# A change to a kernel

A Trainium2 kernel in raw Bass. Each change is traced through the code before it is run; then its result is given, and at the end why.

## The inputs

From the reference program:

~~~python
D_MODEL = 1024
BATCH = 1
SEQ = 256
DEPTH = 2
NORM_EPS = 1e-6
GLA_HEADS = 4
GLA_DV = D_MODEL // 8
GLA_DK = GLA_DV // 2
GLA_LOWRANK = 16
GLA_TAU = 16.0
GLA_CHUNK = 64
NSA_HEADS = 8
NSA_KV_GROUPS = 2
NSA_HEAD_DIM = D_MODEL // 16
CMP_BLOCK = 32
CMP_STRIDE = 16
CMP_HIDDEN = 4 * NSA_HEAD_DIM
SEL_BLOCK = 64
N_SELECT = 8
WINDOW = 512
Q_BLOCK = 128
D_INNER = 2 * D_MODEL
SSM_HEAD_DIM = 64
SSM_HEADS = D_INNER // SSM_HEAD_DIM
SSM_GROUPS = 4
SSM_STATE = 128
CONV_K = 4
SSM_CHUNK = 64
CONV_CH = D_INNER + 2 * SSM_GROUPS * SSM_STATE
FFN_DENSE = ((8 * D_MODEL // 3 + 127) // 128) * 128
N_EXPERTS = 8
TOP_K = 2
FFN_EXPERT = 7 * D_MODEL // 2
N_EVEN = (DEPTH + 1) // 2
N_ODD = DEPTH // 2
HYB_SPLITS = (GLA_HEADS * GLA_DK, GLA_HEADS * GLA_DK, GLA_HEADS * GLA_DV, GLA_LOWRANK, GLA_HEADS * GLA_DV,
              NSA_HEADS * NSA_HEAD_DIM, 6 * NSA_KV_GROUPS * NSA_HEAD_DIM, 3 * NSA_HEADS)
HYB_IN = sum(HYB_SPLITS)
SSM_SPLITS = (D_INNER, CONV_CH, SSM_HEADS)
def setup_inputs(seed=0):
    out = dict(first_inputs(seed))
    for name, value in second_inputs(seed + 1).items():
        if name != "x":
            out[name + "_2"] = value
    return out
def setup_inputs(seed=0):
    import zlib
    import numpy as np
    out = dict(_drawn_inputs(seed))
    spreads = {}
    factors = {'gla_gk_bias': 5.545,
     'nsa_cmp_pe': 5.256,
     'dense_mod_b': 2.887,
     'ssm_conv_b': 4.995,
     'ssm_d': 3.194,
     'moe_mod_b': 2.681,
     'gdn_norm_g_2': 8.0,
     'ffn_conv_b_2': 8.0}
    for name, (base, spread) in spreads.items():
        noise = np.random.default_rng([zlib.crc32(name.encode()), seed]).standard_normal(out[name].shape)
        drawn = base * np.exp(spread * noise) if base else spread * noise
        out[name] = __import__('jax').numpy.asarray(drawn.astype(out[name].dtype))
    for name, factor in factors.items():
        out[name] = (out[name] * factor).astype(out[name].dtype)
    return out
~~~

## The kernel

This version passes the check below. Parts that the changes do not touch are left out, as marked.

~~~python
import numpy as np
import concourse.bass as bass
from concourse import mybir
from concourse.alu_op_type import AluOpType as ALU
from contextlib import ExitStack, contextmanager
F32 = mybir.dt.float32
R32 = mybir.dt.float32r
AF = mybir.ActivationFunctionType
AX = mybir.AxisListType
D = 1024
T = 256
KC = 8
# ... lines 13 to 70 left out
        self.value, self.place, self.left = {}, {}, {}
# ... lines 72 to 74 left out
    def up(self, event=None):
        self.n += self.by
        if event is not None:
            self.book.value[self.name, event] = self.n
        return self.sem, self.by
    def mark(self, event):
        self.book.value[self.name, event] = self.n
    def at(self, event):
        if self.book.counting:
            return self.sem, self.book.value.get((self.name, event), 1)
        return self.sem, self.book.value[self.name, event]
    def now(self):
        return self.sem, self.n
class Done:
    def then_inc(self, *sem):
        return self
DONE = Done()
NOTHING = (None, 0)
class Engine:
    def __init__(self, e):
        self.e, self.passed = e, {}
    def wait_ge(self, sem, n):
        if n > self.passed.get(sem, 0):
            self.passed[sem] = n
            if self.e:
                self.e.wait_ge(sem, n)
# ... lines 101 to 105 left out
    def activation(self, o, i, f, **kw):
        return self.e.activation(o, i, f, **kw) if self.e else DONE
    def table(self):
        return self.e.preload_act_table_set("natural_log_exp_and_others") if self.e else DONE
    def tensor_tensor(self, o, a, b, op):
        return self.e.tensor_tensor(o, a, b, op) if self.e else DONE
# ... lines 112 to 115 left out
    def scalar_tensor_tensor(self, o, a, s, b, op0, op1):
        return self.e.scalar_tensor_tensor(o, a, s, b, op0, op1) if self.e else DONE
    def tensor_copy(self, o, i):
        return self.e.tensor_copy(o, i) if self.e else DONE
    def tensor_reduce(self, o, i, op, negate=False):
        return self.e.tensor_reduce(o, i, AX.X, op, negate=negate) if self.e else DONE
    def reciprocal(self, o, i):
        return self.e.reciprocal(o, i) if self.e else DONE
# ... lines 124 to 158 left out
        self.now = [None] * len(self.tensors)
# ... lines 160 to 165 left out
        self.now[i] = key
        self.book.place[self.name, key] = i
# ... lines 168 to 184 left out
def bc(ap, axis, n):
    a = ap.unsqueeze(axis)
    s = list(a.shape)
    s[axis] = n
    return a.to_broadcast(s)
# ... lines 190 to 200 left out
    for _ in gen:
# ... lines 202 to 243 left out
    def place(self, u):
        return u.home() if u.home else self.slots.of(u.key)
# ... lines 246 to 323 left out
    def put(self, at, name, shape, dt=F32):
# ... lines 325 to 378 left out
        ps = c.banks.take((S.name, "turned", n))
# ... lines 380 to 396 left out
        ps = c.psum.of((S.name, "turned", n))
# ... lines 398 to 400 left out
def modulated_low(c, e, S, hT, hTl, h):
    for j in range(4 * h, 4 * h + 4):
        _, _, k, hs, x = modulated_piece(c, j)
# ... lines 404 to 416 left out
        ps = c.psum.of((S.name, "turned", n))
# ... lines 418 to 426 left out
        ps = c.psum.of((S.name, "turned", n))
# ... lines 428 to 433 left out
        ps = c.psum.of((S.name, "turned", n))
# ... lines 435 to 500 left out
def first(c):
# ... lines 502 to 521 left out
    cols, count = {}, {}
    for block, ps in parts.items():
        count[block] = sum(s.shape[0] for _, s in ps)
        cols[block] = c.sb("v_" + block, [128, count[block]])
        at = 0
# ... lines 527 to 529 left out
    now, later = ("c", "a", "m"), ("b", "g0", "f0", "h0", "g1", "f1", "h1")
# ... lines 531 to 563 left out
        at = 0
        for _, s in parts[b]:
# ... lines 566 to 575 left out
        ps = pool.take(("cols", b))
# ... lines 577 to 582 left out
        ps = c.psum.of(("cols", b))
        e.wait_ge(*S.t.at(("cols", b)))
        e.tensor_copy(cols[b][:, :], ps.t[:, 0:count[b]]).then_inc(*S.v.up(("cols", b)))
        c.psum.leave(("cols", b), S.v)
    def column_sums(e, sig, acc, ready, name, part, pool, ready4=NOTHING):
        ps = pool.take(("mod", name, part))
# ... lines 589 to 598 left out
        ps = c.psum.of(("mod", name, part))
# ... lines 600 to 753 left out
def hybrid(c):
# ... lines 755 to 762 left out
    mix = c.sb("mix", [128, 2, D], ph)
# ... lines 764 to 780 left out
    vs = c.sb("vs", [128, 8], ph)
# ... lines 782 to 849 left out
        for hf in range(2):
# ... lines 851 to 856 left out
        ps = bk1.take(("hyb_vb", j))
        e.wait_ge(*ps.was)
        e.wait_ge(*a.at(("vT", j)))
        for hf in range(2):
# ... lines 861 to 863 left out
        ps = c.psum.of(("hyb_vb", j))
# ... lines 865 to 883 left out
        ps = bk1.take(("hyb_tile", n))
# ... lines 885 to 914 left out
        ps = c.psum.of(("hyb_tile", n))
# ... lines 916 to 940 left out
        ps = None if R <= n < QK or V <= n < Q else c.psum.of(("hyb_tile", n))
# ... lines 942 to 1055 left out
    def gla_vector(e, n):
# ... lines 1057 to 1113 left out
        elif n == NORM:
            og3 = Og[:, :, :, :].rearrange("p h a v -> p (h a) v")
# ... lines 1116 to 1119 left out
            e.tensor_reduce(vs[:, :], sq, ALU.add).then_inc(*v.up())
            e.wait_ge(*v.now())
            e.tensor_scalar(vs[:, :], vs[:, :], 1.0 / 128, ALU.mult, EPS, ALU.add).then_inc(*v.up("gla_var"))
            e.wait_ge(*a.at("gla_rst"))
            e.tensor_tensor(og3, og3, bc(vs[:, :], 2, 128), ALU.mult).then_inc(*v.up())
            e.wait_ge(*v.now())
            e.tensor_tensor(og3, og3, bc(onr[:, :], 1, 8), ALU.mult).then_inc(*v.up())
            e.wait_ge(*v.now())
            e.wait_ge(*a.at(("r", 1)))
            e.tensor_tensor(mix[:, :, 0:512], Og[:, :, :, :].rearrange("p h a v -> p h (a v)"), rs[:, :, :], ALU.mult).then_inc(*v.up("gla"))
# ... lines 1130 to 1144 left out
        for _ in range(3):
# ... lines 1146 to 1154 left out
        ps = bkc.take("nsa_kcT")
# ... lines 1156 to 1163 left out
        ps = bkc.take("nsa_vct")
# ... lines 1165 to 1170 left out
    def compressed_scalar(e):
# ... lines 1172 to 1178 left out
        e.activation(hz[:, :, :], hy[:, :, :], AF.Exp, scale=-2.0 * 0.7978845608028654).then_inc(*a.up("gelu"))
        for _ in range(6):
            yield
    def compressed_vector(e):
        for j in range(2):
# ... lines 1184 to 1186 left out
            for gi in range(2):
                r = KCm[j][:, gi, 0:254]
                r2 = bass.AP(tensor=r.tensor, offset=r.offset, ap=[list(r.ap)[0], [2, 16], [16, 15]])
                e.tensor_tensor(x[:, :, gi, :], r2, bc(pe2[:, j, :], 2, 15), ALU.add).then_inc(*v.up(("xk", j)))
# ... lines 1191 to 1202 left out
        e.reciprocal(z, z).then_inc(*v.up())
# ... lines 1204 to 1206 left out
        for _ in range(3):
# ... lines 1208 to 1215 left out
        ps = c.psum.of("nsa_kcT")
# ... lines 1217 to 1220 left out
        for i in range(2):
            e.wait_ge(*v.at(("hid", 1)))
            e.tensor_copy(hrep[:, i, :, :].rearrange("p (g r) n -> p g r n", r=4), bc(hid[:, 1, i, :, :], 2, 4)).then_inc(*v.up("hrep"))
        ps = c.psum.of("nsa_vct")
# ... lines 1225 to 1229 left out
        e.tensor_tensor(vbd[:, :, :], bc(vct[:, :], 1, 8), bc(K["blockdiag"][:, :], 2, 64), ALU.mult).then_inc(*v.up("vbd"))
# ... lines 1231 to 1248 left out
        ps = bkc.take(("nsa_pc", hf))
# ... lines 1250 to 1253 left out
        ps = bkc.take(("nsa_oc", hf))
# ... lines 1255 to 1259 left out
    def blocks_scalar(e, hf):
        Sc = small[hf][0]
        for _ in range(2):
            yield
        e.wait_ge(*v.at(("Sc", hf)))
        e.activation(Sc[:, :, :], Sc[:, :, :], AF.Exp).then_inc(*a.up(("Sc", hf)))
        for _ in range(2):
            yield
    def blocks_vector(e, hf):
# ... lines 1269 to 1283 left out
        e.tensor_reduce(mxc[:, :], Sc, ALU.max, negate=True).then_inc(*v.up())
# ... lines 1285 to 1287 left out
        e.tensor_tensor(Sc, Sc, bc(mxc[:, :], 2, 16), ALU.add).then_inc(*v.up(("Sc", hf)))
# ... lines 1289 to 1293 left out
        e.reciprocal(smc[:, :], smc[:, :]).then_inc(*v.up())
# ... lines 1295 to 1297 left out
        ps = c.psum.of(("nsa_pc", hf))
# ... lines 1299 to 1302 left out
        ps = c.psum.of(("nsa_oc", hf))
        e.wait_ge(*v.at(("facc", hf)))
        e.wait_ge(*t.at(("oc", hf)))
        e.tensor_tensor(nb[0][:, hf, :].rearrange("p (a d) -> p a d", d=64), ps.t[:, :].rearrange("p (a d) -> p a d", d=64), bc(facc[:, :], 2, 64), ALU.mult).then_inc(*v.up(("nb0", hf)))
        c.psum.leave(("nsa_oc", hf), v)
        yield
    def branch_tensor(e, br):
# ... lines 1310 to 1312 left out
        for hf in range(2):
            qs = slice(hf * 128, hf * 128 + 128)
            nk = (hf + 1) * 128
# ... lines 1316 to 1345 left out
    def branch_scalar(e, br):
        S_, PT_, mx_, sm_ = Sb[br], PTb[br], mxb[br], smb[br]
        for hf in range(2):
            nk = (hf + 1) * 128
            for gi in range(2):
# ... lines 1351 to 1354 left out
                for hd in range(gi * 4, gi * 4 + 4):
                    e.activation(S_[:, hd, 0:nk], S_[:, hd, 0:nk], AF.Exp, bias=mx_[:, hd:hd + 1], accum_out=sm_[:, hd:hd + 1]).then_inc(*a.up(("p", br, hf, hd)))
            for hd in range(0, 8, 2):
                if hd % 4:
# ... lines 1359 to 1362 left out
                    e.activation(PT_[:, hd:hd + 2, 0:hf + 1, :], ps.t[:, 0:2 * nk].rearrange("p (a k q) -> p a k q", a=2, q=128), AF.Copy).then_inc(*a.up(("PT", br, hf)))
# ... lines 1364 to 1366 left out
    def branch_vector(e, br):
# ... lines 1368 to 1370 left out
        for hf in range(2):
            nk = (hf + 1) * 128
            per = 512 // nk
            for gi in range(2):
                for j0 in range(0, 4, per):
# ... lines 1376 to 1379 left out
                    for j in range(j0, j0 + per):
                        hd = gi * 4 + j
                        e.scalar_tensor_tensor(S_[:, hd, 0:nk], K["dist"][:, 256 - nk:256], -SLOPE[hd], ps.t[:, (j - j0) * nk:(j - j0 + 1) * nk], ALU.mult, ALU.add).then_inc(*v.up())
                    c.psum.leave(("nsa_s", br, hf, gi, j0), v)
                e.wait_ge(*v.now())
                e.tensor_reduce(mx_[:, gi * 4:gi * 4 + 4], S_[:, gi * 4:gi * 4 + 4, 0:nk], ALU.max, negate=True).then_inc(*v.up(("max", br, hf, gi)))
                yield
            e.wait_ge(*a.at(("p", br, hf, 7)))
            e.reciprocal(sm_[:, :], sm_[:, :]).then_inc(*v.up())
# ... lines 1389 to 1391 left out
            for hd in range(0, 8, 2):
                if not hd % 4:
# ... lines 1394 to 1397 left out
                    e.tensor_copy(PT_[:, hd:hd + 2, 0:hf + 1, :], ps.t[:, 0:2 * nk].rearrange("p (a k q) -> p a k q", a=2, q=128)).then_inc(*v.up(("PT", br, hf)))
# ... lines 1399 to 1404 left out
            e.tensor_tensor(dst[:, hf, :].rearrange("p (a d) -> p a d", d=64), ps.t[:, :].rearrange("p (a d) -> p a d", d=64), bc(fac_[:, :], 2, 64), ALU.mult).then_inc(*v.up(("branch", br, hf)))
            c.psum.leave(("nsa_o", br, hf), v)
            yield
    def mix_tensor(e, ks):
        for k in ks:
            ps = bt.take(("hyb_mT", k))
            e.wait_ge(*ps.was)
            for h in range(2):
                e.wait_ge(*v.at("gla" if k < 4 else ("mix", h)))
# ... lines 1414 to 1467 left out
    def vector(e):
# ... lines 1469 to 1488 left out
        for hf in range(2):
# ... lines 1490 to 1492 left out
            e.tensor_tensor(o, o, nb[0][:, hf, :], ALU.add).then_inc(*v.up(("mix", hf)))
# ... lines 1494 to 1532 left out
    before = c.hyb
# ... lines 1534 to 1641 left out
def mamba(c):
    io, K, X, xn, vec, ones, gates = c.io, c.K, c.X, c.xn, c.vec, c.ones, c.gates
    before = c.dense
# ... lines 1645 to 1665 left out
    def place(n, *what):
        AT.setdefault(n, []).append(what)
# ... lines 1668 to 1703 left out
    cv = [gates[1][:, i * T:(i + 1) * T] for i in range(3)]
# ... lines 1705 to 1738 left out
        ps = bx.take(("ssm", n))
# ... lines 1740 to 1746 left out
    def tile_scalar(e, n):
        what, r = tiles[n]
        if what == "dt":
# ... lines 1750 to 1753 left out
            e.activation(daT[:, :], daT[:, :], AF.Exp, scale=-1.0).then_inc(*a.up())
            e.wait_ge(*a.now())
            e.activation(daT[:, :], daT[:, :], AF.Ln, bias=1.0).then_inc(*a.up("softplus"))
            e.activation(dcol[:, 2:3], dcol[:, 1:2], AF.Exp).then_inc(*a.up("a"))
            return
        ps = c.psum.of(("ssm", n))
        e.wait_ge(*t.at(("tile", n)))
        if what == "x":
            k = convs.index(r)
            e.wait_ge(*(a.at(("xT", convs[k - 3])) if k > 2 else v.at(("HT", 7))))
            e.activation(cv_of[r], ps.t[:, 0:256], AF.Identity, scale=cw[:, 72 + r:73 + r], bias=cb[:, r:r + 1]).then_inc(*a.up(("conv", r)))
# ... lines 1765 to 1772 left out
        ps = c.psum.of(("ssm", n))
# ... lines 1774 to 1797 left out
    def part_tensor(e, what, i):
        if what == "cols":
# ... lines 1800 to 1806 left out
            m.then_inc(*t.up("cols"))
# ... lines 1808 to 1828 left out
        if what == "y":
# ... lines 1830 to 1832 left out
            e.wait_ge(*v.at(("decays", i)))
# ... lines 1834 to 1845 left out
    def part_scalar(e, what, i):
# ... lines 1847 to 1851 left out
        if what == "exp":
# ... lines 1853 to 1855 left out
            e.activation(E, E, AF.Exp).then_inc(*a.up(("exp", i)))
# ... lines 1857 to 1861 left out
        if what == "rst":
# ... lines 1863 to 1867 left out
            e.activation(x, x, AF.Exp, scale=-0.5).then_inc(*a.up(("rst_g", i)))
# ... lines 1869 to 1872 left out
    def part_vector(e, what, i):
        if what == "cols":
            ps = c.psum.of("ssm_cols")
            e.wait_ge(*t.at("cols"))
            e.tensor_copy(dtc[:, :, :].rearrange("p a b -> p (a b)"), ps.t[:, 0:64]).then_inc(*v.up())
            e.tensor_copy(cmc[:, :, :].rearrange("p a b -> p (a b)"), ps.t[:, 64:128]).then_inc(*v.up("cols"))
# ... lines 1879 to 1887 left out
        if what == "rows":
            E = EB[i % 2]
            e.wait_ge(*v.at("cols"))
# ... lines 1891 to 1900 left out
        if what == "decays":
            E = EB[i % 2]
            e.wait_ge(*a.at(("exp", i)))
            e.wait_ge(*v.at(("CB", i // 2)))
            for k, hd in heads(i):
                for part, cs in ((0, slice(0, 256)), (1, slice(256, 384))):
                    e.scalar_tensor_tensor(E[:, k, cs], E[:, k, cs], dtc[:, part, hd:hd + 1], CB[:, hd // 8, cs], ALU.mult, ALU.mult).then_inc(*v.up(("decays", i)))
# ... lines 1908 to 1993 left out
def experts(c):
    io, K, X, xn, ones, gates = c.io, c.K, c.X, c.xn, c.ones, c.gates
    before = c.mamba
# ... lines 1997 to 2036 left out
    def at(n):
        return n // PER, n % PER
# ... lines 2039 to 2105 left out
        ps = ubanks.take((S.name, "hT", x, j))
# ... lines 2107 to 2112 left out
        ps = c.psum.of((S.name, "hT", x, j))
# ... lines 2114 to 2120 left out
        ps = c.psum.of((S.name, "hT", x, j))
# ... lines 2122 to 2125 left out
        for hf in range(2):
# ... lines 2127 to 2134 left out
        for hf in range(2):
# ... lines 2136 to 2261 left out
        ps = c.banks.take("moe_logits")
# ... lines 2263 to 2266 left out
        for hf in range(2):
# ... lines 2268 to 2270 left out
        ps = c.banks.take("moe_pos")
# ... lines 2272 to 2279 left out
    def routed_scalar(e):
        e.wait_ge(*M.v.at("L"))
        e.activation(L[:, :, :], L[:, :, :], AF.Exp).then_inc(*M.a.up("L"))
        for s in range(6):
            gather_scalar(e, M, 0, 0, s)
    def routed_vector(e):
        v = M.v
        ps = c.psum.of("moe_logits")
# ... lines 2288 to 2293 left out
        for hf in range(2):
            lj, le = bc(L[:, hf, :], 1, 8), bc(L[:, hf, :], 2, 8)
# ... lines 2296 to 2300 left out
        e.tensor_tensor(p1, p1, bc(K["tie"][:, :], 1, 2), ALU.mult).then_inc(*v.up("tied"))
        e.wait_ge(*v.at("max"))
        e.tensor_tensor(L[:, :, :], L[:, :, :], bc(e1_[:, :], 2, 8), ALU.subtract).then_inc(*v.up("L"))
# ... lines 2304 to 2309 left out
        ps = c.psum.of("moe_pos")
# ... lines 2311 to 2325 left out
        e.reciprocal(e1_[:, :], e1_[:, :]).then_inc(*v.up())
        e.wait_ge(*v.now())
        e.tensor_tensor(gt[:, :, :], gt[:, :, :], bc(e1_[:, :], 2, 8), ALU.mult).then_inc(*v.up("gate"))
# ... lines 2329 to 2338 left out
    def gpsimd(e):
        before.wait_for(e, "end")
        e.dma_start(rw[:, :, :], io["moe_router"][0].rearrange("(k p) e -> p k e", p=128)).then_inc(*router_landed.up("router"))
        e.dma_start(fn[:, :], io["final_norm"].partition_broadcast(128)).then_inc(*norm_landed.up("norm"))
        M.g.mark("end")
        again.g.mark("end")
    def turned_half(e, S, sig, dve):
        e.wait_ge(*c.side.v.at(("mod", "moe", "cols")))
        for n in ((0, 2) if dve else (1, 3)):
# ... lines 2348 to 2351 left out
            for k in range(4):
# ... lines 2353 to 2355 left out
                else:
                    e.activation(o, i, AF.Identity, scale=s1[:, k0 + k:k0 + k + 1], bias=s2[:, k0 + k:k0 + k + 1]).then_inc(*sig.up(("HT", n)))
# ... lines 2358 to 2385 left out
    def vector(e):
# ... lines 2387 to 2402 left out
        e.wait_ge(*norm_landed.at("norm"))
# ... lines 2404 to 2410 left out
def layer(c, l):
    io, K, X, xn, ones, vec = c.io, c.K, c.X, c.xn, c.ones, c.vec
    before = c.again if l == 0 else c.layer0
# ... lines 2414 to 2425 left out
    def at(kb, name, shape, dt=F32):
        return c.put(B + kb, f"{name}{l}", shape, dt)
    hcol, gnr = c.put(8.375 + l / 16, f"hcol{l}", [64, 4]), c.put(8.625, f"gnr{l}", [128, 128])
    FUh, FUl = at(0, "uh_ffn_", [128, 3, 2048], R32), at(24, "ul_ffn_", [128, 3, 2048], R32)
    hF, hFl = at(48, "HTf", [128, KC, T], R32), at(56, "HTlf", [128, KC, T], R32)
    fTh, fTl = at(64, "fhTh", [128, 22, T], R32), at(86, "fhTl", [128, 22, T], R32)
    cg, cu = [at(108 + i, f"cg{i}_", [128, T]) for i in range(3)], [at(111 + i, f"cu{i}_", [128, T]) for i in range(3)]
    Uh, Ul = at(0, "uh_in_", [128, 3, 1024], R32), at(24, "ul_in_", [128, 3, 1024], R32)
    hT, hTl = at(48, "HTm", [128, KC, T], R32), at(56, "HTlm", [128, KC, T], R32)
    cv, rt = [at(12 + i, f"gcv{i}_", [128, T]) for i in range(3)], [at(15 + i, f"rt{i}_", [128, T]) for i in range(3)]
    ga, gc = at(18, "ga", [64, T]), at(19, "gc", [4, T])
    PT = at(12, "PTm", [128, 8, 2, 128])
    zsl, vbt = at(20, "zsl", [128, 2, 512]), at(36, "vbt", [128, 2, 512])
    levels, cmask, perm = at(40, "levels", [128, 896]), at(43.5, "cmask", [128, 128]), at(44, "perm", [128, 128])
    cos, sin, reset = at(44.5, "cos", [128, T]), at(45.5, "sin", [128, T]), at(46.5, "reset", [128, T])
    Xi, Ci, AAb, P = [at(64 + 4 * i, n, [128, 8, 128]) for i, n in enumerate(("Xi", "Ci", "AAb", "P"))]
    qr, qk = at(80, "qr", [128, 8, T]), at(88, "qk", [128, 12, T])
    kd, S1 = at(100, "kd", [128, 4, 128]), at(102, "S1", [128, 4, 128])
    Xt, DT = at(104, "Xt", [128, 8, 128]), at(108, "DT", [128, 8, 128])
# ... lines 2445 to 2451 stand in the diff
    units = [Unit(("ab", l), (KC, 8), slice(0, KC), slice(0, 8), True)]
    tiles = [("ab", 0)]
    for what, i in (("conv", 1), ("qk", 0), ("conv", 0), ("qk", 1), ("conv", 2)):
        units += column_units((what, l, i), 512, 128)
# ... lines 2456 to 2460 left out
    unit_of = {m: n for n, m in enumerate(tiles)}
    convs = [r for what, r in tiles if what == "conv"]
    cv_of = {r: cv[k % 3] for k, r in enumerate(convs)}
# ... lines 2464 to 2468 left out
    FU = Units(S, "ffn", up_units + down_units(("ffn", l), 22), 2048, buffers=(FUh, FUl))
    EARLY, OUT_EARLY, FFN_EARLY, LEAD = 2, 3, 3, 2
    AT = {}
    def place(n, *what):
# ... lines 2473 to 2494 stand in the diff
            place(SOLVE + 2 * n + 1, "px", n)
    for r in range(8):
        place(unit_of["qk", r] + 1, "rotate", r)
    place(11, "square", 0)
    place(13, "last_conv", 3)
    place(13, "square", 1)
    for j in range(2):
        place(14, "norm", j)
# ... lines 2503 to 2523 stand in the diff
    LAST = max(AT) + 1
    bx, bsolve, batt = c.pool(range(3)), c.pool(range(3, 6)), c.pool(range(6, 8))
    gcw = vec[f"gconv{l}"]
    w01, w2_, wb = vec[f"fconv{l}"], vec[f"fconv2{l}"], vec[f"fconvb{l}"]
# ... lines 2528 to 2530 left out
    def sync(e):
# ... lines 2532 to 2534 left out
        for what, i in (("conv", 1), ("qk", 0), ("conv", 0), ("qk", 1), ("conv", 2)):
            c.columns(e, (what, l, i), Wl, (2056 if what == "qk" else 0) + i * 512, 512)
# ... lines 2537 to 2542 left out
    def gpsimd(e):
# ... lines 2544 to 2549 left out
        for i, n in enumerate(("gdn_dt_bias_2", "gdn_a_log_2")):
# ... lines 2551 to 2553 left out
        e.dma_start(gnr[:, :], io["gdn_norm_g_2"][l].partition_broadcast(128)).then_inc(*tables_landed.up("tables"))
# ... lines 2555 to 2557 left out
        e.wait_ge(*v.at(("attended", 1)))
        for i, n in enumerate(("ln1_g_2", "ln1_b_2")):
            e.dma_start(lnr[:, i, :], io[n][l].partition_broadcast(128)).then_inc(*rows_landed.up("rows"))
        e.wait_ge(*v.at(("X", 1)))
        for i, n in enumerate(("ln2_g_2", "ln2_b_2")):
# ... lines 2563 to 2589 left out
    def active(e, r):
        e.wait_ge(*v.at(("conv", r)))
        e.activation(qk[:, r, :], cv_of[r][:, :], AF.Silu).then_inc(*a.up(("qk", r)))
    def tile_scalar(e, n):
        what, r = tiles[n]
        if what == "conv":
# ... lines 2596 to 2598 left out
            if k > 2:
                e.wait_ge(*a.at(("qk", convs[k - 3])))
# ... lines 2601 to 2603 left out
        elif what == "qk":
# ... lines 2605 to 2618 left out
        ps = c.psum.of(key(what, r))
# ... lines 2620 to 2627 left out
    idb = bc(K["ident"][:, :], 1, 4)
    def four_tensor(e, pool, what, left, right):
        ps = pool.take(key(what))
# ... lines 2631 to 2634 left out
    def part_tensor(e, what, *i):
        i = i[0] if len(i) == 1 else i
        if what == "cols":
            ps = batt.take(key("cols"))
# ... lines 2639 to 2642 left out
            m.then_inc(*t.up("cols"))
        if what == "decay":
            ps = batt.take(key("decay", i))
            e.wait_ge(*ps.was)
            e.matmul(ps.t[:, 0:256], K["ident"][0:64, i:i + 1].to_broadcast([64, 128]), gb[:, :])
            e.matmul(ps.t[:, 256:512], K["ident"][0:64, 32 + i:33 + i].to_broadcast([64, 128]), gb[:, :]).then_inc(*t.up(("decay", i)))
        if what == "norm":
            ps = bsolve.take(key("norm", i))
# ... lines 2651 to 2654 left out
            m.then_inc(*t.up(("norm", i)))
        if what == "aa":
            s = slice(i * 128, (i + 1) * 128)
            e.wait_ge(*v.at(("qn", 3)))
            four_tensor(e, batt, ("aa", i), lambda k: qk[:, 4 + k, s], lambda k: qk[:, 4 + k, s])
        if what == "att":
            s = slice(i * 128, (i + 1) * 128)
            e.wait_ge(*v.at(("qn", 1)))
            four_tensor(e, batt, ("att", i), lambda k: qk[:, 4 + k, s], lambda k: qk[:, k, s])
        if what == "kd":
            ps = batt.take(key("kd"))
            e.wait_ge(*ps.was)
            e.wait_ge(*v.at(("qn", 3)))
            for k in range(4):
                m = e.transpose(ps.t[:, k * 128:(k + 1) * 128], qk[:, 4 + k, 0:128], K["ident"])
            m.then_inc(*t.up("kd"))
        if what == "values":
            ps = batt.take(key("vtm", i))
            e.wait_ge(*ps.was)
            e.wait_ge(*a.at(("qk", 11)))
            for k in range(4):
                m = e.transpose(ps.t[:, k * 128:(k + 1) * 128], qk[:, 8 + k, i * 128:(i + 1) * 128], K["ident"])
# ... lines 2677 to 2700 left out
        if what == "s1":
            e.wait_ge(*v.at("u0"))
            e.wait_ge(*v.at("kd"))
            four_tensor(e, bsolve, "s1", lambda k: kd[:, k, :], lambda k: UU[:, 0, k, :])
# ... lines 2705 to 2707 left out
        if what == "ks":
            e.wait_ge(*v.at("s1"))
            four_tensor(e, bsolve, "ks", lambda k: qk[:, 4 + k, 128:256], lambda k: S1[:, k, :])
# ... lines 2711 to 2714 left out
        if what == "qs":
            four_tensor(e, bsolve, "qs", lambda k: qk[:, k, 128:256], lambda k: S1[:, k, :])
# ... lines 2717 to 2720 left out
        if what == "scores":
            hf, gi, j0 = i
            nk = (hf + 1) * 128
# ... lines 2724 to 2726 left out
            for j in range(j0, j0 + 512 // nk):
                m = e.matmul(ps.t[:, (j - j0) * nk:(j - j0 + 1) * nk], qr[gi * 64:gi * 64 + 64, j, hf * 128:(hf + 1) * 128], qr[gi * 64:gi * 64 + 64, 4 + j, 0:nk])
            m.then_inc(*t.up(("s", hf, gi, j0)))
        if what == "p":
# ... lines 2731 to 2734 left out
            for j in range(2):
                for k in range(hf + 1):
                    m = e.transpose(ps.t[:, (j * (hf + 1) + k) * 128:(j * (hf + 1) + k + 1) * 128], Sm[:, hd + j, k * 128:(k + 1) * 128], K["ident"])
            m.then_inc(*t.up(("p", hf, hd)))
        if what == "attended":
# ... lines 2740 to 2748 left out
    def part_scalar(e, what, *i):
        i = i[0] if len(i) == 1 else i
        if what == "ab":
            e.table()
# ... lines 2753 to 2755 left out
            e.activation(ga[32:36, :], ps.t[0:4, 256:512], AF.Exp, scale=-1.0).then_inc(*a.up("ab"))
# ... lines 2757 to 2759 left out
            e.activation(gc[:, :], gc[:, :], AF.Exp, scale=-1.0).then_inc(*a.up())
            e.wait_ge(*a.now())
            e.activation(gc[:, :], gc[:, :], AF.Ln, bias=1.0).then_inc(*a.up("softplus"))
            e.wait_ge(*columns_landed.at("columns"))
            e.activation(hcol[0:4, 2:3], hcol[0:4, 1:2], AF.Exp).then_inc(*a.up("decay"))
        if what == "last_conv":
            active(e, i)
# ... lines 2767 to 2773 stand in the diff
            e.wait_ge(*a.now())
            e.activation(x, x, AF.Exp, scale=-0.5).then_inc(*a.up(("scaled", i)))
        if what == "decays":
            e.wait_ge(*v.at(("decay", 3)))
            e.activation(DT[:, :, :], DT[:, :, :], AF.Exp).then_inc(*a.up("DT"))
            e.activation(eg[:, :].rearrange("p (h a) -> p h a", h=2), col[:, :, 0:4], AF.Exp).then_inc(*a.up("eg"))
# ... lines 2780 to 2788 left out
            e.wait_ge(*t.at("o0"))
            e.activation(flat(Og[:, 0, :, :]), ps.t[:, :], AF.Copy).then_inc(*a.up("o0"))
            c.psum.leave(key("o0"), a)
# ... lines 2792 to 2801 stand in the diff
            e.wait_ge(*t.at(("p", hf, hd)))
            if hf:
                e.wait_ge(*t.at(("o", 0)))
            e.activation(PT[:, hd:hd + 2, 0:hf + 1, :], ps.t[:, 0:256 * (hf + 1)].rearrange("p (a k q) -> p a k q", a=2, q=128), AF.Copy).then_inc(*a.up(("PT", hf)))
            c.psum.leave(key("p", hf, hd), a)
        if what == "normed":
            e.table()
            e.wait_ge(*v.at("gdn_var"))
            e.activation(vs[:, :], vs[:, :], AF.Ln).then_inc(*a.up())
            e.wait_ge(*a.now())
            e.activation(vs[:, :], vs[:, :], AF.Exp, scale=-0.5).then_inc(*a.up("gdn_rst"))
# ... lines 2813 to 2822 left out
        ps = c.psum.of(key(what))
# ... lines 2824 to 2826 left out
    def part_vector(e, what, *i):
# ... lines 2828 to 2833 left out
        if what == "gate":
# ... lines 2835 to 2838 left out
            e.wait_ge(*a.at("decay"))
# ... lines 2840 to 2847 left out
            e.reciprocal(gb[32:36, :], ga[32:36, :]).then_inc(*v.up("gb"))
        if what == "cols":
            ps = c.psum.of(key("cols"))
            e.wait_ge(*t.at("cols"))
            e.tensor_copy(col[:, :, :].rearrange("p h c -> p (h c)"), ps.t[:, 0:128]).then_inc(*v.up("cols"))
            c.psum.leave(key("cols"), v)
        if what == "decay":
            ps = c.psum.of(key("decay", i))
            e.wait_ge(*t.at(("decay", i)))
            e.wait_ge(*v.at("cols"))
            for h in range(2):
                e.tensor_scalar(DT[:, h * 4 + i, :], ps.t[:, h * 128:(h + 1) * 128], col[:, h, i:i + 1], ALU.subtract, 0.0, ALU.min).then_inc(*v.up(("decay", i)))
            e.tensor_copy(brow[:, i, :], ps.t[:, 256:512]).then_inc(*v.up(("brow", i)))
            c.psum.leave(key("decay", i), v)
        if what == "decays":
# ... lines 2863 to 2866 left out
            e.tensor_copy(vs[:, 0:4], DT[:, 0:4, 127]).then_inc(*v.up("last_decay"))
            e.wait_ge(*v.now())
            e.tensor_tensor(DT[:, :, :], DT[:, :, :], bc(K["causal"][:, :], 1, 8), ALU.mult).then_inc(*v.up("masked"))
        if what == "square":
            e.wait_ge(*a.at(("qk", 2 * i + 1)))
            e.tensor_tensor(sq[:, 2 * i:2 * i + 2, :], qk[:, 2 * i:2 * i + 2, :], qk[:, 2 * i:2 * i + 2, :], ALU.mult).then_inc(*v.up(("sq", i)))
        if what == "scaled":
            x = sq[:, 2 * i:2 * i + 2, :].rearrange("p a t -> p (a t)")
            q = qk[:, 2 * i:2 * i + 2, :].rearrange("p a t -> p (a t)")
            e.wait_ge(*a.at(("scaled", i)))
# ... lines 2877 to 2880 left out
        if what in ("aa", "att"):
            hs = slice(i * 4, i * 4 + 4)
            o = AAb if what == "aa" else DT
# ... lines 2884 to 2886 left out
            if what == "att":
                e.wait_ge(*v.at(("aa", 1)))
            e.tensor_tensor(flat(o[:, hs, :]), ps.t[:, :], flat(DT[:, hs, :]), ALU.mult).then_inc(*v.up((what, i)))
            c.psum.leave(key((what, i)), v)
            if what == "aa":
# ... lines 2892 to 2894 left out
        if what == "kd":
            ps = c.psum.of(key("kd"))
            e.wait_ge(*v.at("last_decay"))
            e.wait_ge(*t.at("kd"))
            e.tensor_tensor(kd[:, :, :], ps.t[:, :].rearrange("p (a d) -> p a d", d=128), bc(vs[:, 0:4], 2, 128), ALU.mult).then_inc(*v.up("kd"))
            c.psum.leave(key("kd"), v)
        if what == "values":
            ps = c.psum.of(key("vtm", i))
            e.wait_ge(*t.at(("vtm", i)))
            e.tensor_tensor(vtm[:, i, :, :], ps.t[:, :].rearrange("p (a d) -> p a d", d=128), bc(col[:, i, 32:36], 2, 128), ALU.mult).then_inc(*v.up(("vtm", i)))
            c.psum.leave(key("vtm", i), v)
        if what == "rotate":
# ... lines 2907 to 2911 left out
            e.tensor_tensor(rt[i % 3][:, :], ps.t[:, 0:256], sin[:, :], ALU.mult).then_inc(*v.up(("rot", i)))
# ... lines 2913 to 2954 left out
        if what == "normed":
            og3 = Og[:, :, :, :].rearrange("p h a v -> p (h a) v")
# ... lines 2957 to 2959 left out
            e.wait_ge(*t.at("o1"))
            e.tensor_tensor(sq3, og3, og3, ALU.mult).then_inc(*v.up())
            e.wait_ge(*v.now())
            e.tensor_reduce(vs[:, :], sq3, ALU.add).then_inc(*v.up())
# ... lines 2964 to 2972 stand in the diff
        if what == "out":
            e.wait_ge(*t.at(("PX", 6, 1)))
            e.wait_ge(*t.at(("s", 1, 1, 2)))
            O.split_lo(e, i)
        if what == "scores":
            hf, gi, j0 = i
            nk = (hf + 1) * 128
            per = 512 // nk
            ps = c.psum.of(key("s", hf, gi, j0))
            sv = Sm[:, :, :].rearrange("p (j g) k -> p g j k", g=2)[:, gi, j0:j0 + per, :]
            bv = ps.t[:, 0:per * nk].rearrange("p (j k) -> p j k", k=nk)
            e.wait_ge(*t.at(("s", hf, gi, j0)))
            if hf:
                e.wait_ge(*t.at(("p", 0, 6)))
            e.tensor_tensor(sv[:, :, nk - 128:nk], bv[:, :, nk - 128:nk], bc(cmask[:, :], 1, per), ALU.add).then_inc(*v.up(("s", hf)))
            if hf:
                e.tensor_copy(sv[:, :, 0:128], bv[:, :, 0:128]).then_inc(*v.up(("s", hf)))
# ... lines 2990 to 2996 stand in the diff
            e.wait_ge(*t.at(("p", hf, hd)))
            if hf:
                e.wait_ge(*t.at(("o", 0)))
            else:
                e.wait_ge(*g.at(("qr", 7)))
                e.wait_ge(*a.at(("qk", 11)))
            e.tensor_copy(PT[:, hd:hd + 2, 0:hf + 1, :], ps.t[:, 0:256 * (hf + 1)].rearrange("p (a k q) -> p a k q", a=2, q=128)).then_inc(*v.up(("PT", hf)))
            c.psum.leave(key("p", hf, hd), v)
# ... lines 3005 to 3014 stand in the diff
        if what == "rotate":
            e.wait_ge(*tables_landed.at("tables"))
            e.wait_ge(*t.at(("rot", i)))
            e.tensor_tensor(qr[:, i, :], qr[:, i, :], cos[:, :], ALU.mult).then_inc(*g.up())
            e.wait_ge(*g.now())
            e.wait_ge(*v.at(("rot", i)))
            e.tensor_tensor(qr[:, i, :], qr[:, i, :], rt[i % 3][:, :], ALU.add).then_inc(*g.up(("qr", i)))
        if what == "cx":
            for h in range(2):
# ... lines 3024 to 3030 left out
                e.tensor_tensor(Ci[:, s, :], AAb[:, s, :], bc(levels[:, i * 128:(i + 1) * 128], 1, 4), ALU.mult).then_inc(*g.up(("C", i, h)))
    def mix_tensor(e, ks):
        for k in ks:
            ps = c.banks.take(key("mT", k))
            e.wait_ge(*ps.was)
            for h in range(2):
                e.wait_ge(*v.at("gdn" if k < 4 else ("attended", h)))
                m = e.transpose(ps.t[:, h * 128:(h + 1) * 128], mix[:, h, k * 128:(k + 1) * 128], K["ident"])
# ... lines 3039 to 3050 left out
    def post_scalar(e, which):
        e.table()
        for h in range(2):
            e.wait_ge(*v.at((which, "mv", h)))
            e.activation(rs_[:, h:h + 1], mv[:, h, 1:2], AF.Ln, bias=ln_eps[:, :]).then_inc(*a.up())
            e.wait_ge(*a.now())
            e.activation(rs_[:, h:h + 1], rs_[:, h:h + 1], AF.Exp, scale=-0.5).then_inc(*a.up((which, "rst", h)))
# ... lines 3058 to 3136 left out
    def scalar(e):
# ... lines 3138 to 3162 left out
        for n in range(FFN_EARLY, len(FU) + AHEAD):
# ... lines 3164 to 3166 left out
            if 0 <= m < NF and m % 2:
                for f in range(2):
                    i = m - 1 + f
                    for what, x, k, r in (("cg", cg, m - 1, i), ("cu", cu, m, 22 + i)):
# ... lines 3171 to 3174 left out
                        e.activation(x[i % 3][:, :], ps.t[:, 0:256], AF.Identity, scale=w2_[:, r:r + 1], bias=wb[:, r:r + 1]).then_inc(*a.up((what, i)))
# ... lines 3176 to 3240 left out
def program(nc, io, cn, out):
# ... lines 3242 to 3271 left out
    with c.ctx, nc.Block() as block:
        @block.sync
        def _(e):
            sync(Engine(e))
        @block.tensor
        def _(e):
            tensor(Engine(e))
        @block.vector
        def _(e):
            vector(Engine(e))
        @block.scalar
        def _(e):
            scalar(Engine(e))
        @block.gpsimd
        def _(e):
# ... lines 3287 to 3309 left out
~~~

## The check

Each version is built for the chip and then run in the instruction-level simulator with its race detector on. The run must end, and the outputs must be finite and agree with the reference within bounds. A version can fail by a data race, a semaphore race, a deadlock, NaN or inf, wrong values, a read of memory that it has not written, or a refusal by the build. The simulator fills memory that was never written with NaN and refuses most reads of bytes that still belong to an earlier tile.

## Change 1, to the kernel above

~~~diff
--- before.py
+++ after.py
@@ -2445,7 +2445,8 @@
     sq, UU, Og = at(112, "sq", [128, 8, T]), at(112, "U", [128, 2, 4, 128]), at(116, "Ogd", [128, 2, 4, 128])
     vtm, gb = at(120, "vtm", [128, 2, 4, 128]), at(124, "gb", [64, T])
     col, eg, nbe = at(125, "col", [128, 2, 64]), at(125.5, "eg_", [128, 8]), at(125.5625, "nbe", [128, 4])
-    vs, mx, sm = [at(125.625 + i / 16, n, [128, 8]) for i, n in enumerate(("gvs", "mxm", "smm"))]
+    vs, mx, sm = [at(125.625 + i / 16, n, [128, 2, 8]) for i, n in enumerate(("gvs", "mxm", "smm"))]
+    vs = vs[:, 0, :]
     Sm, mix = c.put(0, f"Sm{l}", [128, 8, 256]), xn
     mh, ml = at(88, "mixTh", [128, 8, T], R32), at(96, "mixTl", [128, 8, T], R32)
     brow = P[:, :, :].rearrange("p (i a) t -> p i (a t)", a=2)
@@ -2473,22 +2474,21 @@
         AT.setdefault(n, []).append(what)
     place(1, "ab")
     place(2, "gate")
-    place(3, "cols")
+    place(4, "cols")
     place(4, "square", 2)
     for n in range(2):
-        place(4, "decay", n)
-        place(5, "decay", 2 + n)
+        place(5, "decay", n)
+        place(6, "decay", 2 + n)
     place(5, "last_conv", 7)
-    place(5, "norm", 2)
     place(5, "square", 3)
-    place(6, "norm", 3)
-    place(6, "scaled", 2)
-    place(6, "scaled", 3)
-    place(6, "decays")
+    for j in (2, 3):
+        place(6, "norm", j)
+        place(7, "scaled", j)
+    place(7, "decays")
     for h in range(2):
-        place(7, "aa", h)
-    place(8, "kd")
-    SOLVE = 8
+        place(8, "aa", h)
+    place(9, "kd")
+    SOLVE = 9
     for n in range(7):
         place(SOLVE + 2 * n, "cx", n)
         if n:
@@ -2503,21 +2503,22 @@
     for j in range(2):
         place(14, "scaled", j)
         place(15, "att", j)
+    for k in range(2):
+        place(18, "scores", 0, k, 0)
+    place(19, "exp", 0)
+    for i in range(4):
+        place(20 + i // 2, "p", 0, 2 * i)
+        place(22 + i // 2, "scores", 1, i // 2, i % 2 * 2)
     place(21, "last_conv", 11)
     for h in range(2):
         place(21 + h, "values", h)
+    place(24, "exp", 1)
+    place(25, "attended", 0)
     for n, what in ((23, "u0"), (24, "s1"), (25, "o0"), (25, "ks"), (26, "qs"), (26, "u1"), (27, "o1"), (27, "og"), (28, "normed")):
         place(n, what)
-    for k in range(2):
-        place(18, "scores", 0, k, 0)
-    place(21, "exp", 0)
     for i in range(4):
-        place(22 + i // 2, "p", 0, 2 * i)
-        place(24 + i // 2, "scores", 1, i // 2, i % 2 * 2)
-        place(26 + i, "p", 1, 2 * i)
-    place(25, "attended", 0)
-    place(25, "exp", 1)
-    place(30, "attended", 1)
+        place(26 + i // 2, "p", 1, 2 * i)
+    place(28, "attended", 1)
     place(29, "z")
     for i in range(OUT_EARLY):
         place(27 + i, "out", i)
@@ -2767,7 +2768,8 @@
         if what == "scaled":
             x = sq[:, 2 * i:2 * i + 2, :].rearrange("p a t -> p (a t)")
             ps = c.psum.of(key("norm", i))
-            e.table()
+            if i in (0, 2):
+                e.table()
             e.wait_ge(*t.at(("norm", i)))
             e.activation(x, ps.t[:, :], AF.Ln, bias=c.eps[:, :]).then_inc(*a.up())
             c.psum.leave(key("norm", i), a)
@@ -2792,10 +2794,8 @@
         if what == "exp":
             nk = (i + 1) * 128
             e.wait_ge(*v.at(("max", i)))
-            if i:
-                e.wait_ge(*v.at(("attended", 0)))
             for hd in range(8):
-                e.activation(Sm[:, hd, 0:nk], Sm[:, hd, 0:nk], AF.Exp, bias=mx[:, hd:hd + 1], accum_out=sm[:, hd:hd + 1]).then_inc(*a.up(("p", i, hd)))
+                e.activation(Sm[:, hd, 0:nk], Sm[:, hd, 0:nk], AF.Exp, bias=mx[:, i, hd:hd + 1], accum_out=sm[:, i, hd:hd + 1]).then_inc(*a.up(("p", i, hd)))
         if what == "p" and i[1] % 4:
             hf, hd = i
             ps = c.psum.of(key("p", hf, hd))
@@ -2964,9 +2964,8 @@
             e.wait_ge(*v.now())
             e.tensor_scalar(vs[:, :], vs[:, :], 1.0 / 128, ALU.mult, EPS, ALU.add).then_inc(*v.up("gdn_var"))
             e.wait_ge(*a.at("gdn_rst"))
-            e.tensor_tensor(og3, og3, bc(vs[:, :], 2, 128), ALU.mult).then_inc(*v.up())
-            e.wait_ge(*v.now())
-            e.tensor_tensor(og3, og3, bc(gnr[:, :], 1, 8), ALU.mult).then_inc(*v.up())
+            for k in range(8):
+                e.scalar_tensor_tensor(og3[:, k, :], og3[:, k, :], vs[:, k:k + 1], gnr[:, :], ALU.mult, ALU.mult).then_inc(*v.up())
             e.wait_ge(*v.now())
             e.wait_ge(*a.at(("z", 1)))
             e.tensor_tensor(mix[:, :, 0:512], Og[:, :, :, :].rearrange("p h a v -> p h (a v)"), zsl[:, :, :], ALU.mult).then_inc(*v.up("gdn"))
@@ -2990,7 +2989,7 @@
             c.psum.leave(key("s", hf, gi, j0), v)
             if (gi, j0) == (1, 4 - per):
                 e.wait_ge(*v.at(("s", hf)))
-                e.tensor_reduce(mx[:, :], Sm[:, :, 0:nk], ALU.max, negate=True).then_inc(*v.up(("max", hf)))
+                e.tensor_reduce(mx[:, hf, :], Sm[:, :, 0:nk], ALU.max, negate=True).then_inc(*v.up(("max", hf)))
         if what == "p" and not i[1] % 4:
             hf, hd = i
             ps = c.psum.of(key("p", hf, hd))
@@ -3005,10 +3004,10 @@
         if what == "attended":
             ps = c.psum.of(key("o", i))
             e.wait_ge(*a.at(("p", i, 7)))
-            e.reciprocal(sm[:, :], sm[:, :]).then_inc(*v.up())
+            e.reciprocal(sm[:, i, :], sm[:, i, :]).then_inc(*v.up())
             e.wait_ge(*v.now())
             e.wait_ge(*t.at(("o", i)))
-            e.tensor_tensor(mix[:, i, 512:1024].rearrange("p (a d) -> p a d", d=64), ps.t[:, :].rearrange("p (a d) -> p a d", d=64), bc(sm[:, :], 2, 64), ALU.mult).then_inc(*v.up(("attended", i)))
+            e.tensor_tensor(mix[:, i, 512:1024].rearrange("p (a d) -> p a d", d=64), ps.t[:, :].rearrange("p (a d) -> p a d", d=64), bc(sm[:, i, :], 2, 64), ALU.mult).then_inc(*v.up(("attended", i)))
             c.psum.leave(key("o", i), v)
     def part_gpsimd(e, what, *i):
         i = i[0] if len(i) == 1 else i
~~~

### Trace

1. Hunks in order.
 - Buffers: `vs, mx, sm` become `[128, 2, 8]`; `vs` is narrowed to plane 0.
 - Early places: `cols` 3→4, `decay` 4/5→5/6, `norm` 2 and 3 at 6, `scaled` and `decays` at 7, `aa` at 8, `kd` at 9, `SOLVE` 8→9.
 - Late places: `exp` 0 at 19, `p` 0 at 20/21, `scores` 1 at 22/23, `exp` 1 at 24, `p` 1 at 26/27, `attended` 1 at 28. `last_conv` 11 stays at 21.
 - `scaled`: table load only for i in (0, 2).
 - `exp`: the `attended` wait goes; `mx`, `sm` are indexed by half.
 - `normed`: two tensor_tensor become eight scalar_tensor_tensor.
 - max, reciprocal and product are indexed by half.

2. Space. The stride is 1/16 KiB = 64 bytes; `[128, 2, 8]` F32 is 2·8·4 = 64 bytes. `vs` covers 125.625 to 125.6875, `mx` to 125.75, `sm` to 125.8125. The three abut without overlap. A neighbour above 125.8125 would be in left-out lines; no printed line puts one there.

3. `vs = vs[:, 0, :]` is an AP of [128, 8]. `vs[:, 0:4]`, `vs[:, :]` and `vs[:, k:k+1]` all index it legally. The last is a [P, 1] scalar operand, which VectorE takes.

4. Does the removed wait `("attended", 0)` in `exp` leave a hazard? It kept exp 1 from overwriting `sm` before half 0 was used. Half 0 now uses `sm[:, 0]`, half 1 `sm[:, 1]`. For `Sm`, the scores of half 1 wait on `t.at(("p", 0, 6))` before writing, and exp 1 waits on `("max", 1)`, which follows those writes. The removed wait is covered.

5. `normed`: eight instructions touch disjoint `og3[:, k, :]`, each after `e.wait_ge(*a.at("gdn_rst"))`. The following `e.wait_ge(*v.now())` counts all eight. `gnr` is [128, 128], matching each slice. Legal and ordered.

6. Early schedule. `gate` at 2, `cols` at 4, `decay` 0, 1 at 5 and 2, 3 at 6, then `decays` at 7, whose scalar side waits `v.at(("decay", 3))`. `aa` at 8 follows `scaled` 2, 3 at 7. The last `cx` is 9 + 12 = 21, the last `px` 9 + 13 = 22, `u0` at 23. Producers still precede consumers. The dropped table loads leave Ln and Exp after a load of the same set within the pair; whether another function runs between the pair depends on left-out lines.

7. Late schedule, buffers first. `PT = at(12, ...)` is 8 KiB, 12 to 20. `cv` is 12 to 15, `rt` 15 to 18, `ga` 18, `gc` 19. The order of conv tiles is 4..7, 0..3, 8..11, so conv 11 has k = 11 and uses `cv[2]`, at 14 to 15. `PT[:, 2]` begins at 12 + 2 = 14 KiB, the same bytes.

8. Tiles: ab is 0, conv 4..7 are 1..4, qk 0..3 are 5..8, conv 0..3 are 9..12, qk 4..7 are 13..16, conv 8..11 are 17..20. Conv 11 is tile 20, and its Silu is `place(21, "last_conv", 11)`, which calls `active(e, 11)` on ScalarE and raises `("qk", 11)`. Before the change `p` of half 0 began at 22, after it. Now `p` (0,0) and (0,2) sit at 20, (0,4) and (0,6) at 21, and the latter two are appended to `AT[21]` ahead of `last_conv`.

9. Can the VectorE `p` (0,0) at step 20 get past `e.wait_ge(*a.at(("qk", 11)))`? That count comes from ScalarE at step 21. ScalarE must first do `p` (0,2) at 20 and `p` (0,6) at 21, because it takes the parts with `i[1] % 4`. `p` (0,6) waits `t.at(("p", 0, 6))`, and TensorE issues (0,6) after (0,4).

10. Bank count. The pool line of `p` is left out; `batt = c.pool(range(6, 8))` is the attention pool by its name, with two banks. On two banks: (0,0) takes one and is freed by VectorE, which is stuck; (0,2) takes the other and is freed by ScalarE; (0,4) takes either the stuck one or this freed one, and is to be freed by VectorE behind (0,0). (0,6) then has no bank. The ring is: VectorE (0,0) needs qk 11, ScalarE qk 11 needs its (0,6), TensorE (0,6) needs a bank, and the bank needs VectorE (0,0). With a four-bank pool this ring could open if no other user held a bank.

11. A second way to the same ring: `active` also waits `v.at(("conv", 11))`, raised by VectorE for tile 20. If the left-out vector loop runs the parts of step 20 before tile 20, `p` (0,0) blocks the very taps it depends on, whatever the pool. If the tile runs first, only step 10 applies.

12. Is the memory itself safe? The ScalarE branch of `p` for half 0 waits only on `t.at(("p", 0, 2))`, with no wait on `("conv", 11)` or qk 11. It writes `PT[:, 2:4, 0:1, :]`, 14 to 14.5 and 15 to 15.5 KiB, at step 20. The VectorE taps of conv 11 use `cv[2]` at 14 to 15 KiB, and `active` 11 reads it at step 21. So if the tile precedes the parts, this write comes before the Silu and spoils its input. Formerly `last_conv` at 21 and `p` at 22 placed that write later.

13. Remaining places: `scores` 1 at 22/23 wait on `("p", 0, 6)` from 21; `attended` 0 at 25 precedes `p` 1 at 26, whose `t.at(("o", 0))` wait is therefore behind its producer. These close.

14. Weighing: moving `p` of half 0 ahead of `last_conv` 11 makes VectorE wait on a ScalarE event that sits behind work needing VectorE to free banks. With two attention banks, or parts taken before the tile, that stops on every schedule. The overwrite of `cv[2]` is a data race in the remaining case and the main rival. The forecast is a hang, with the race as second.

Verdict before the run: it deadlocks (chance of passing: 6 in 100).

### Result

The version deadlocked.

~~~text
DeadlockException: Deadlock detected!
simulate(): machine quiescent with 13 timeline(s) still parked — deadlock:
  Core 0: DVE waits for ACT, ACT waits for PE, PE waits for DVE.
  The program has branches, so an instruction said to be still to come may never run.
  Core 0: DVE is stuck at I-24052 (TensorCopy, kernel.py:119): layer0_scalar (Sem164) is 95 and must be >= 97. ACT I-28343 (Activation, kernel.py:107) would add 1, but ACT is stuck at it; 172 more instructions would add to it.
  Core 0: ACT is stuck at I-28343 (Activation, kernel.py:107): layer0_tensor (Sem165) is 87 and must be >= 89. PE I-15533 (Matmult, kernel.py:105) would add 1, but comes 2 instructions af
~~~

## Trying a fix

Steps 9 and 10 found this ring: VectorE's `tensor_copy` of `p` (0,0) needs `layer0_scalar` 97 and sees 95, and ScalarE needs `layer0_tensor` 89 and sees 87. Step 12's overwrite of `cv[2]` goes with it. The message is cut inside TensorE's part.

~~~diff
--- before.py
+++ after.py
@@ -2507,8 +2507,8 @@
         place(18, "scores", 0, k, 0)
     place(19, "exp", 0)
+    place(21, "last_conv", 11)
     for i in range(4):
-        place(20 + i // 2, "p", 0, 2 * i)
-        place(22 + i // 2, "scores", 1, i // 2, i % 2 * 2)
-    place(21, "last_conv", 11)
+        place(21 + i // 2, "p", 0, 2 * i)
+        place(23 + i // 2, "scores", 1, i // 2, i % 2 * 2)
     for h in range(2):
         place(21 + h, "values", h)
@@ -2803,4 +2803,6 @@
             if hf:
                 e.wait_ge(*t.at(("o", 0)))
+            else:
+                e.wait_ge(*a.at(("qk", 11)))
             e.activation(PT[:, hd:hd + 2, 0:hf + 1, :], ps.t[:, 0:256 * (hf + 1)].rearrange("p (a k q) -> p a k q", a=2, q=128), AF.Copy).then_inc(*a.up(("PT", hf)))
             c.psum.leave(key("p", hf, hd), a)
~~~

`last_conv` 11 now precedes every `p` of half 0, as `last_conv` 7 precedes `square` 3 within step 5. The new ScalarE wait orders its `PT` copy after the Silu that reads `cv[2]`. `scores` of half 1 move to 23 and 24, behind `p` (0,6) at 22, and `exp` 1 still follows them within 24. The remaining risk is a second fault after this point, likely around `attended` 1 at 28 or a left-out bank or buffer. Chance of passing: 77 in 100.

The patched version passed the check.

The pass confirms that `last_conv` 11 ahead of `p` half 0 opens the ring; it cures the fault. The added ScalarE wait cannot open a ring, since a wait only adds order; the moved lines do that. The kernel that passed has no such wait. No run tested the two parts of the patch apart, and the patched version was not run on a chip. Given up is one step of the change: `p` half 0 sits at 21 and 22, `scores` 1 at 23 and 24, still a step ahead of the kernel's places. `attended` 1 at 28 raised no second fault.

## Why change 1 failed

A wait may not depend on work that cannot proceed before it; this follows from the code and the message. In the passing kernel `place(21, "last_conv", 11)` came ahead of every `p` of half 0, which began at 22, so the Silu was not queued behind a `p` copy of half 0, whose transposes wait for VectorE to go on past its own `qk` 11 wait. That this last link is a bank is inferred, since the pool line is left out and the message is cut there.

A chip would hang too: the Trainium skill, in "Debugging Trainium Hangs", names an unsatisfiable set of semaphore waits as a cause of hangs.

The trace in hindsight. The forecast of a hang was right. Steps 8 to 10 decided it: the `qk` 11 wait, the order inside `AT[21]`, and the bank held by (0,0).

Step 10 errs in "(0,6) then has no bank": the count is 87 and ScalarE needs 89, so something before (0,6) is also unissued; likely TensorE parks at (0,4). Its two-bank pool rested on the name `batt` and a left-out line; the ring in the message supports it.

Step 11's order of tile and parts stays open, since ScalarE parks at a tensor wait first. Step 12's overwrite of `cv[2]` by `PT[:, 2:4, 0:1, :]` recounts correctly (index 11, 11 % 3 = 2, 14 KiB). The printed part of the message reports no race, though ScalarE, if it is parked at (0,6), had already made that write. The patched version keeps the overlap and orders the write after the Silu.

To carry over. When work is moved earlier in a step table, take each wait that moves with it, find the step and the list position of its producer on the other engine, and check whether that producer, or anything queued ahead of it, depends, directly or through a third engine, on something that the waiting engine does only after the wait, such as freeing a bank. If the wait guards shared bytes, it can go only once the buffers no longer overlap or another order covers the same accesses.
